# A change to a kernel

A Trainium2 kernel in raw Bass. Each change is traced through the code before it is run; then its result is given, and at the end why.

## The inputs

From the reference program:

~~~python
D_MODEL = 2048
BATCH = 1
SEQ = 512
DEPTH = 1
CHUNK = 64
D_MIX = D_MODEL
ATTN_WIDTH = D_MIX // 2
SSD_WIDTH = D_MIX - ATTN_WIDTH
ATTN_HEAD_DIM = 128
ATTN_Q_HEADS = ATTN_WIDTH // ATTN_HEAD_DIM
ATTN_KV_HEADS = 2
ROPE_THETA = 500000.0
ROPE_PARTIAL_DIV = 4
IDX_HEADS = 16
IDX_HEAD_DIM = 64
IDX_TOPK_MAX = 256
Q_BLOCK = 128
SSD_HEAD_DIM = 64
SSD_HEADS = SSD_WIDTH // SSD_HEAD_DIM
SSD_GROUPS = 4
SSD_HEADS_PER_GROUP = SSD_HEADS // SSD_GROUPS
SSD_STATE = 128
SSD_CONV = 4
SSD_CHUNK = CHUNK
SSD_XBC_WIDTH = SSD_WIDTH + 2 * SSD_GROUPS * SSD_STATE
DEEPNORM_ALPHA = (2.0 * DEPTH) ** 0.25
DEEPNORM_BETA = (8.0 * DEPTH) ** -0.25
LN_EPS = 1e-5
RMS_EPS = 1e-5
IN_WIDTHS = (
    ATTN_Q_HEADS * ATTN_HEAD_DIM,
    ATTN_KV_HEADS * ATTN_HEAD_DIM,
    ATTN_KV_HEADS * ATTN_HEAD_DIM,
    ATTN_WIDTH,
    IDX_HEADS * IDX_HEAD_DIM,
    IDX_HEAD_DIM,
    IDX_HEADS,
    SSD_WIDTH,
    SSD_XBC_WIDTH,
    SSD_HEADS,
)
IN_TOTAL = sum(IN_WIDTHS)
VALUE_COL = 2
def setup_inputs(seed=0):
    out = dict(first_inputs(seed))
    for name, value in second_inputs(seed + 1).items():
        if name != "x":
            out[name + "_2"] = value
    return out
def setup_inputs(seed=0):
    import zlib
    import numpy as np
    out = dict(_drawn_inputs(seed))
    spreads = {}
    factors = {'conv_b': 7.585,
     'ln_b': 3.834,
     'norm1_g_2': 5.291,
     'gm_norm_g_2': 8.0,
     'gm_bs_2': 4.269,
     'q_norm_g_2': 8.0,
     'k_norm_g_2': 8.0,
     'out_norm_g_2': 6.091,
     'norm2_g_2': 4.954,
     'b_group_2': 8.0,
     'b_route_2': 8.0}
    for name, (base, spread) in spreads.items():
        noise = np.random.default_rng([zlib.crc32(name.encode()), seed]).standard_normal(out[name].shape)
        drawn = base * np.exp(spread * noise) if base else spread * noise
        out[name] = __import__('jax').numpy.asarray(drawn.astype(out[name].dtype))
    for name, factor in factors.items():
        out[name] = (out[name] * factor).astype(out[name].dtype)
    return out
~~~

## The kernel

This version passes the check below. Parts that the changes do not touch are left out, as marked.

~~~python
import concourse.bass as bass
from concourse import mybir
from contextlib import ExitStack
import numpy as np
F32 = mybir.dt.float32
I32 = mybir.dt.int32
ALU = mybir.AluOpType
ACT = mybir.ActivationFunctionType
AX = mybir.AxisListType
P = 128
S = 512
D = 2048
TT = S // P
KD = D // P
BLK = 64
NE, NG, EPG, DE = 32, 4, 8, 256
NOVER = 16
KEPT, TWINS = 3, 2
TWIN_AT = (10, 18)
NST = NE + TWINS
NCOL = NST + NOVER + 2
# ... lines 22 to 40 left out
TURN_OF.update({n: n for n in range(NST, NCOL)})
def host_constants():
# ... lines 43 to 53 left out
    parts = {
        "ident": (p == f),
# ... lines 56 to 66 left out
        "pick_no": (tok[:, None, :] + np.array([1.0, 1.0 + S])[None, :, None]).reshape(P, 2 * TT),
        "half_off": p // BLK - 2.0,
        "row_no": p,
        "nowhere": 4.0 * S * 8 + 2.0 * p,
# ... lines 71 to 73 left out
        "turn_no": np.broadcast_to(np.array([TURN_OF[c] for c in range(NCOL)], np.float32)[None, :], (P, NCOL)),
# ... lines 75 to 86 left out
    def do(self, ins, sem=None, value=None):
        if sem is None:
            self.n += 1
            ins.then_inc(self.own, 1)
            self.last = (self.own, self.n)
        else:
            if value is None:
                value = self.counts[sem.name] = self.counts.get(sem.name, 0) + 1
            ins.then_inc(sem, 1)
            self.last = (sem, value)
    def settle(self):
        self.eng.wait_ge(*self.last)
def program(nc, a, out):
    ctx = ExitStack()
    with ctx:
        def sb(name, shape, dt=F32):
            return ctx.enter_context(nc.sbuf_tensor(name, shape, dt))
        sems = {}
        def sem(name):
            if name not in sems:
                sems[name] = ctx.enter_context(nc.semaphore(name))
            return sems[name]
# ... lines 109 to 112 left out
        RA = sb("RA", [P, 10240])
        RG = sb("RG", [P, 6144])
        cst = sb("cst", [P, CONST.shape[1]])
        C = {k: cst[:, i:j] for k, (i, j) in COLS.items()}
        ident = C["ident"]
        ps = [ctx.enter_context(nc.psum_tensor(f"bank{i}", [P, 512], F32)) for i in range(8)]
# ... lines 119 to 153 left out
        kiT = sb("kiT", [P, S])[:, :]
# ... lines 155 to 180 left out
        def tri(part, j):
            return part[:, off[j]:off[j] + S - P * j]
        hsq = RA[:, 5376:5888].rearrange("p (t e) -> p t e", t=TT)
        gate = RG[:, 4096:6144]
        gate2 = RA[:, 7680:8704]
        gtmp = RA[:, 2048:2560]
        homes = [RX[:, 0:4096], RX[:, 4096:8192], RG[:, 0:4096], RW[:, 0:4096], RW[:, 4096:8192], RM[:, 0:4096], RM[:, 4096:8192], RH[:, 0:4096], RH[:, 4096:8192]]
        pieces = [x[:, 2048 * s:2048 * s + 2048] for x in homes for s in range(2)]
        GATE0, UP0, GATE1, UP1, DOWN0, DOWN1 = range(6)
        def half_in(n):
            return pieces[n % PIECES].rearrange("p (j n) -> p j n", j=8)
        def half_out(n):
            return pieces[n % PIECES]
        xg = [RA[:, b:b + 1024] for b in (2048, 3072, 8704)]
        xgx = [x.rearrange("p (q j) -> p j q", j=8) for x in xg]
        xgT = [RG[:, 4096 + 1024 * u:4096 + 1024 * (u + 1)].rearrange("p (j h s) -> p j h s", j=8, h=2) for u in range(2)]
        yb = [RA[:, 1024 * u:1024 * u + 1024] for u in range(2)]
        xmul = RA[:, 4096:5120].rearrange("p (j h s) -> p j h s", j=8, h=2)
        GUs = [RA[:, 5632 + 256 * u:5888 + 256 * u] for u in range(2)]
        SGt = [RA[:, 5120 + 128 * u:5248 + 128 * u].rearrange("p (m s) -> p m s", m=2) for u in range(2)]
        hb = [RA[:, 5376 + 128 * u:5504 + 128 * u].rearrange("p (m s) -> p m s", m=2) for u in range(2)]
        Hh = RH[:, :].rearrange("p (t h q j) -> p t h j q", t=TT, h=2, j=8)
# ... lines 203 to 208 stand in the diff
        flat = SM[:, :, :].rearrange("p t e -> p (t e)")
        t1, Gm = flat[:, 0:256], flat[:, 256:384]
        dtb = sb("dtb", [P, 16])
        alog = sb("alog", [P, 16])
        dsk = sb("dsk", [P, 16])
        packrow = sb("packrow", [108, P])
        pack = sb("pack", [P, 108])
        dtx = RA[:, 9984:10048].rearrange("p (t h) -> p t h", t=TT)
        dmx = RA[:, 10048:10112].rearrange("p (t h) -> p t h", t=TT)
        dna = RA[:, 10112:10176].rearrange("p (t h) -> p t h", t=TT)
        dt_ = sb("dt_", [P, TT, 16])
        dtA = sb("dtA", [P, TT, 16])
        ea = alog
        nacum = sb("nacum", [P, TT, 16])
        tot = sb("tot", [P, TT, 16])
        dec = sb("dec", [P, TT, 16])
        eac = sb("eac", [P, TT, 16])
        cdec = sb("cdec", [P, TT, 16])
        ss = sb("ss", [P, 32])
# ... lines 228 to 236 left out
        MV = sb("MV", [P, 6, KD])
# ... lines 238 to 263 left out
        e2v = sb("e2v", [P, TT])
        E1 = RA[:, 6512:6640].rearrange("p (t e) -> p t e", t=TT)
        E2 = RA[:, 6640:6768].rearrange("p (t e) -> p t e", t=TT)
        EM = RA[:, 6768:6896].rearrange("p (t e) -> p t e", t=TT)
        E12 = RA[:, 6512:6768].rearrange("p (k t e) -> p k t e", k=2, t=TT)
        prod = RA[:, 7200:7456].rearrange("p (k t e) -> p k t e", k=2, t=TT)
        cnt = RA[:, 7456:7680].rearrange("p (e n) -> p e n", n=7)
        passed = RA[:, 6144:6200].rearrange("p (m n) -> p m n", n=7)
        over_of = RA[0:1, 6400:6400 + NOVER * NE].rearrange("p (b e) -> p b e", e=NE)
        spent = [x[:, :, :].rearrange("p t h -> p (t h)") for x in (dt_, dtA, nacum, tot)]
        nbk, bend = spent[2][:, 0:NE], spent[2][:, NE:2 * NE]
        rank_, full64, slot, blk = (spent[3][:, 8 * n:8 * n + 8] for n in range(4))
        twin, dyn, upto_e, held = (RA[:, b:b + NE] for b in (7344, 7376, 7408, 7200))
        later = spent[3][:, 32:64]
        per_e = RA[:, 7232:7328].rearrange("p (v e) -> p v e", v=3)
        dots = RG[:, 4096:4864].rearrange("p (v m e) -> p v m e", v=3, e=NE)
        E8 = RA[:, 6512:6768].rearrange("p (m e) -> p m e", e=NE)
        dot = RA[:, 7200:7224].rearrange("p (v m) -> p v m", v=3)
        perm_of, permf = RA[:, 6512:6544], RA[:, 6544:6545]
        permi = sb("permi", [P, 1], I32)
# ... lines 284 to 290 stand in the diff
        first_rs = cdec[:, 0, 0:KEPT]
        found = RA[:, 7456:7456 + 3 * NCOL].rearrange("p (v b) -> p v b", v=3)
        slot_w, slot_rs = found[:, 1], found[:, 2]
        turn_of, is_later, pick_dest = (RA[:, 7620 + 8 * n:7628 + 8 * n] for n in range(3))
        OSB = RA[:, 0:1024].rearrange("p (m s) -> p m s", m=8)
        wab = sb("wab", [P, 2 * TT])
        blke = RA[0:1, 6912:6912 + NOVER]
        blki = sb("blki", [1, NOVER], I32)
        nbi = sb("nbi", [1, 1], I32)
        IDX = [sb(f"IDX{u}", [P, 1], I32) for u in range(2)]
        ODX = [sb(f"ODX{u}", [P, 2], I32) for u in range(2)]
        WDX = [sb(f"WDX{u}", [P, 2]) for u in range(2)]
        SDX = [sb(f"SDX{u}", [P, 1]) for u in range(2)]
        rows_d = nc.dram_tensor("rows_d", (TT * 16, P), F32, kind="Internal").ap()
        gates_d = nc.dram_tensor("gates_d", (2, D), F32, kind="Internal").ap()
        res_d = nc.dram_tensor("res_d", (S, D), F32, kind="Internal").ap()
        go_d = nc.dram_tensor("go_d", (P, 3, NOVER + 2), I32, kind="Internal").ap()
        slot_d = nc.dram_tensor("slot_d", (P, 3, NOVER + 2), F32, kind="Internal").ap()
        w_in, w_out, w_in2, w_out2 = a["w_in"][0], a["w_out"][0], a["w_in_2"][0], a["w_out_2"][0]
# ... lines 310 to 343 left out
        landed = [0, 0, 0, 0]
        slots_in_turn = [0, 1, 2, 3]
        for c, ch in enumerate(chunks):
            for q in loading(c, slots_in_turn[len(loads):len(loads) + len(quarters(c))]):
                s = slots_in_turn[len(loads)]
                landed[s] += 32 if ch[0] in ("small", "out2") else 16
                load_of[c, q] = (s, landed[s])
# ... lines 351 to 360 left out
        def left(c, name):
            if c in FAST_TAIL:
                if name[0] == "S":
# ... lines 364 to 367 left out
            if name[0] == "S":
# ... lines 369 to 447 left out
        def plan_inside(c):
            for kt in range(KD):
# ... lines 450 to 505 left out
                if t in LOGITS_AT:
                    for r in range(2):
                        plan(("S", LOGITS_AT[t], r), 4 + r)
# ... lines 509 to 549 left out
        def filled(eng, key):
            b, n = use[key]
            eng.wait_ge(bank_full[b], n + 1)
            return ps[b]
# ... lines 554 to 567 left out
        def column(n):
            return BLOCKS[n][1] if n < NST else n
# ... lines 570 to 573 left out
        landed_dense = [0] * 14 + landed
# ... lines 575 to 580 left out
        def _(sp):
# ... lines 582 to 605 left out
            ident_cols = slice(*COLS["ident"])
            sp.dma_start(ident, a["const"][:, ident_cols]).then_inc(sem("ident_landed"), 16)
# ... lines 608 to 673 left out
            for w in range(2):
                sp.wait_ge(sem(f"xg_landed{w}"), 16)
# ... lines 676 to 696 left out
            with sp.Fori(0, NOVER // 4) as i:
                with sp.If(i * 4 < over):
                    for w in range(4):
# ... lines 700 to 702 left out
                        sp.wait_ge(sem("half_up"), i * 4 + (NST + OVER_FREED[w]))
                        sp.dma_start(pieces[at[GATE0]], wgv[0][e]).then_inc(piece_landed[at[GATE0]], 16)
                        sp.dma_start(pieces[at[UP0]], wuv[0][e]).then_inc(piece_landed[at[UP0]], 16)
                        sp.wait_ge(sem("up_done"), i * 4 + (NST + OVER_FREED[w]))
                        sp.dma_start(pieces[at[GATE1]], wgv[1][e]).then_inc(piece_landed[at[GATE1]], 16)
                        sp.dma_start(pieces[at[UP1]], wuv[1][e]).then_inc(piece_landed[at[UP1]], 16)
                        sp.wait_ge(sem("down_done"), i * 4 + (NST + OVER_FREED[w]))
# ... lines 710 to 712 left out
        def _(pool):
# ... lines 714 to 752 left out
            def gather(w, index):
                pool.indirect_dma_start(out=xg[w], out_offset=None, in_=res_rows, in_offset=bass.IndirectOffsetOnAxis(ap=index, axis=0),
                                        bounds_check=2 * S - 1, oob_is_err=False).then_inc(sem(f"xg_landed{w}"), 16)
            def write(w, index):
                pool.indirect_dma_start(out=out_rows, out_offset=bass.IndirectOffsetOnAxis(ap=index, axis=0), in_=yb[w], in_offset=None,
                                        bounds_check=2 * S - 1, oob_is_err=False).then_inc(sem(f"y_added{w}"), 16)
            def add(w, index):
                pool.indirect_dma_start(out=out_rows, out_offset=bass.IndirectOffsetOnAxis(ap=index, axis=0), in_=yb[w], in_offset=None,
                                        bounds_check=2 * S - 1, oob_is_err=False, compute_op=ALU.add).then_inc(sem(f"y_added{w}"), 16)
# ... lines 762 to 768 left out
            for b in range(NST):
# ... lines 770 to 776 left out
                write(b % 2, first_gi[:, column(b):column(b) + 1])
                if b + 3 < NST + 2:
                    gather(b % 3, gi[:, column(b + 3):column(b + 3) + 1])
                if b:
                    pool.wait_ge(sem(f"y_added{1 - b % 2}"), 32 * ((b + 1) // 2))
                add(b % 2, later_gi[:, column(b):column(b) + 1])
                if b == 1:
                    for n, table in enumerate((gi, first_gi, later_gi)):
                        pool.dma_start(go_d[:, n, :], table[:, NST:NCOL]).then_inc(sem("over_stored"), 16)
                    for n, table in enumerate((slot_w, held_back, slot_rs)):
                        pool.dma_start(slot_d[:, n, :], table[:, NST:NCOL]).then_inc(sem("over_stored"), 16)
            with pool.Fori(0, NOVER // 4) as i:
                with pool.If(i * 4 < over):
                    for w in range(4):
# ... lines 791 to 795 left out
                        pool.dma_start(SDX[u][:, :], slot_d[:, 2, bass.ds(i * 4 + (w + 2), 1)], allow_slow_non_contiguous=True).then_inc(sem(f"wd_landed{u}"), 16)
                        pool.wait_ge(sem("y_taken"), i * 4 + (NST + 1 + w))
# ... lines 798 to 800 left out
                        pool.wait_ge(sem(f"y_added{1 - u}"), i * 64 + (16 * NST + 32 * ((w + 1) // 2)))
# ... lines 802 to 805 left out
        def _(pe):
            def claim(key):
# ... lines 808 to 810 left out
                return ps[b]
# ... lines 812 to 815 left out
            def transposes(key, srcs):
                bk = claim(key)
                for n, src in enumerate(srcs):
                    ins = nc.tensor.transpose(bk[0:src.shape[1], n * P:n * P + src.shape[0]], src, ident[0:src.shape[0], 0:src.shape[0]])
# ... lines 820 to 839 left out
            def logits(u):
# ... lines 841 to 845 left out
                for r in range(2):
                    key = ("S", u, r)
# ... lines 848 to 861 left out
            def zbank(h, j):
                bk = ps[use["Z", h, (0, 1, 2, 1)[j]][0]]
                return bk[:, 384:512] if j == 3 else bk[:, 0:S - P * j]
            def scores(h):
# ... lines 866 to 871 left out
                for j in (0, 1, 3, 2):
                    ins = nc.tensor.matmul(zbank(h, j), kT2[:, h, j * P:(j + 1) * P], qT2[:, h, j * P:S], start=j != 3, stop=True, skip_group_check=True)
                    if j != 1:
                        full(ins, ("Z", h, (0, 1, 2, 1)[j]))
            def log_a(h):
                pe.wait_ge(sem("fail_ready"), h + 1)
                for j in (0, 1, 3, 2):
                    bk = zbank(h, j)
                    n = S - P * j
                    for jj in range(j, 4):
                        nc.tensor.matmul(bk[:, (jj - j) * P:n], C["neg_from"] if jj == j else C["neg_ones"], tri(SPall, jj),
                                         start=False, stop=False, skip_group_check=True)
                    ins = nc.tensor.matmul(bk[:, 0:P], ident, C["not_before"], start=False, stop=True, skip_group_check=True)
# ... lines 885 to 1027 left out
            def project_seven(c):
                token_major = chunks[c][5]
                kt = 0
                for n, (name, factor, q, _) in enumerate(SEVEN):
# ... lines 1032 to 1034 left out
                    if factor[0] == "S":
# ... lines 1036 to 1042 left out
                    for k in range(half):
                        for j in range(2):
                            part, tile = slice(256 * j, 256 * j + 256), slice(j * P, j * P + P)
                            x, y = (a[:, k, tile], b[:, k, :]) if token_major else (b[:, k, tile], a[:, k, :])
                            ins = nc.tensor.matmul(bk[:, part], x, y, start=name not in ("M2", "M3") and k + j == 0, stop=k == half - 1, skip_group_check=True)
# ... lines 1048 to 1057 left out
            def project_tiles(c, between):
                act = {"out": M, "out2": yT}.get(chunks[c][0], X)
                kk = chunks[c][4]
                for j in range(4):
# ... lines 1062 to 1065 left out
                    for q in quarters(c):
# ... lines 1067 to 1070 left out
                        for k in range(8):
                            kt = 8 * h + k
                            ka = (kt + 8) % KD if c == LAST_OUT else kt
                            ins = nc.tensor.matmul(bk[:, 256 * n:256 * n + 256], act[:, ka, j * P:(j + 1) * P], quarter(c, q)[:, k, :],
                                                   start=q == (0, 0) and k == 0, stop=kt == kk - 1, skip_group_check=True)
# ... lines 1076 to 1095 left out
            def route_first():
                bk = claim("LT")
                pe.wait_ge(sem("router_folded"), 1)
                for k in range(8):
                    pe.wait_ge(*freed(("hR", k)))
                    lo = 64 * (k % 2)
                    ins = nc.tensor.matmul(bk[lo:lo + 36, :], WR[:, k, :], XP[:, k, :], start=k < 2, stop=False, skip_group_check=True)
                ins.then_inc(sem("first_routed"), 1)
            def route_rows(tt):
                bk = ps[use["LT"][0]]
                for q in range(2):
                    pe.wait_ge(*freed(("hS", tt, q)))
                for j in range(8):
                    lo = 64 * (j % 2)
                    ins = nc.tensor.matmul(bk[lo:lo + 36, tt * P:(tt + 1) * P], WR[:, 8 + j, :], XS[tt % 2][:, j, :], start=False, stop=tt == 3 and j >= 6,
                                           skip_group_check=True)
# ... lines 1112 to 1190 left out
            for x in range(2):
                bk = claim(("LTT", x))
                rows = slice(64 * x, 64 * x + 36)
                for tt in range(TT):
                    ins = nc.tensor.transpose(bk[:, tt * 36:(tt + 1) * 36], LTs[rows, tt * P:(tt + 1) * P], ident[rows, rows])
                full(ins, ("LTT", x))
            bk = claim("rank")
            pe.wait_ge(sem("choice_ready"), 1)
            nc.tensor.matmul(bk[:, 0:P], C["before"], EM.rearrange("p t e -> p (t e)"), start=True, stop=False, skip_group_check=True)
            for s in range(TT):
                ins = nc.tensor.matmul(bk[:, (s + 1) * NE:P + NE].rearrange("p (t e) -> p t e", e=NE), C["ones"],
                                       EM[:, s, :].unsqueeze(1).to_broadcast([P, TT - s, NE]), start=False, stop=s == TT - 1, skip_group_check=True)
            full(ins, "rank")
            bk = claim("slots0")
            pe.wait_ge(sem("first_onehots"), 1)
            for m in range(8):
                ins = nc.tensor.matmul(bk[:, 0:2 * KEPT], OS[:, m, :], BV0[:, m].rearrange("p v b -> p (v b)"), start=m == 0, stop=m == 7)
            full(ins, "slots0")
            pe.wait_ge(sem("first_tables"), 1)
            def slots():
                bk = claim("slots")
                pe.wait_ge(sem("onehots_ready"), 1)
                for back, spots in ((0, OS), (3 * NCOL, OSB)):
                    for m in range(8):
# ... lines 1215 to 1226 stand in the diff
                    for lo, w in ((0, wg), (64, wu)):
                        ins = nc.tensor.matmul(ps[2][lo:lo + 64, 0:256], xgT[u][:, j, h, :], w[:, j, :], start=h + j == 0, stop=h + j == 8)
                ins.then_inc(sem("up_done" if h else "half_up"), 1)
            def turn_gu(u):
                for m in range(2):
                    ins = nc.tensor.transpose(ps[3][:, m * P:(m + 1) * P], GUs[u][:, m * P:(m + 1) * P], ident)
                ins.then_inc(sem("gu_turned"), 1)
            def down(u, m, wd):
                for n in range(2):
                    for half in range(2):
                        ins = nc.tensor.matmul(ps[4 + n][64 * half:64 * half + 64, :], hb[u][:, m, :],
                                               wd[:, 1024 * half + n * 512:1024 * half + (n + 1) * 512], start=m == 0, stop=m == 1)
# ... lines 1239 to 1245 stand in the diff
                    over = pe.value_load(nbi[0:1, 0:1], min_val=0, max_val=NOVER - 1)
                u, pos = b % 2, BLOCKS[b][0]
                pe.wait_ge(sem("xt_ready"), b + 1)
                if b:
                    pe.wait_ge(sem("gu_copied"), b)
                for h in range(2):
                    landed(6 * pos + 2 * h)
                    landed(6 * pos + 2 * h + 1)
                    gate_up(u, h, half_in(6 * pos + 2 * h), half_in(6 * pos + 2 * h + 1))
                if b == 0:
                    slots()
                pe.wait_ge(sem("gu_copied"), b + 1)
# ... lines 1258 to 1264 stand in the diff
                for m in range(2):
                    landed(6 * pos + DOWN0 + m)
                    down(u, m, half_out(6 * pos + DOWN0 + m))
            with pe.Fori(0, NOVER // 4) as i:
                with pe.If(i * 4 < over):
                    for w in range(4):
                        u = w % 2
                        at = OVER_PIECES[w]
                        pe.wait_ge(sem("xt_ready"), i * 4 + (NST + w + 1))
                        pe.wait_ge(sem("gu_copied"), i * 4 + (NST + w))
                        for h in range(2):
                            for n in (at[2 * h], at[2 * h + 1]):
                                pe.wait_ge(piece_landed[n], i * (32 if n >= 12 else 16) + (landed_dense[n] + 16 * (in_static[n] + (2 if w == 3 else 1))))
                            gate_up(u, h, half_in(at[2 * h]), half_in(at[2 * h + 1]))
# ... lines 1279 to 1285 stand in the diff
                            n = at[DOWN0 + m]
                            pe.wait_ge(piece_landed[n], i * (32 if n >= 12 else 16) + (landed_dense[n] + 16 * (in_static[n] + (2 if w == 3 else 1))))
                            down(u, m, half_out(n))
        @block.scalar
        def _(act):
            st = Steps(act, sem("act_done"))
            def fn(dst, src, func, s=None, v=None, **kw):
                st.do(nc.scalar.activation(dst, src, func, **kw), s, v)
            act.dma_start(H[:, :, 0:512], x_rows[:, :, 0:512]).then_inc(sem("ident_landed"), 16)
            for kt in range(1, KD, 2):
                bk = filled(act, ("xT", kt))
                fn(X[:, kt, :], bk[:, :], ACT.Copy, *freed(("xT", kt)))
                if kt == 1:
                    act.wait_ge(sem("ident_landed"), 48)
                    fn(csil[:, :], ccol[:, :], ACT.Silu, sem("csil_ready"))
            def pair(bk):
                return bk[:, :].rearrange("p (t n) -> p t n", t=2)
            def take_product(c, name, dst, func, done=None):
                key = ("P", c, name)
                src = pair(filled(act, key))
# ... lines 1306 to 1315 left out
            def take_post(c):
                kind = chunks[c][0]
                i = c - first[kind]
                for key in posts(c):
# ... lines 1320 to 1329 left out
                    elif kind == "q2":
                        fn(qT2[:, j, :], bk[:, :], ACT.Copy, *freed(key), scale=pack[:, 102:103])
                    elif kind == "k2":
                        fn(kT2[:, j, :], bk[:, :], ACT.Copy, *freed(key), scale=pack[:, 97:98])
            def work(c):
# ... lines 1335 to 1384 left out
                if kind in ("q2", "k2"):
                    act.wait_ge(sem("mean_ready"), ("q2", "k2").index(kind) + 1)
                    fn(rs[:, 0:16], rs[:, 0:16], ACT.Sqrt, sem("root_ready"))
# ... lines 1388 to 1404 left out
            def last_rows():
# ... lines 1406 to 1419 left out
                for u in range(2):
                    fn(xg[u], C["ones"][:, 0:1].to_broadcast([P, 1024]), ACT.Copy, sem("xg_zero"), scale=0.0)
# ... lines 1422 to 1458 left out
                        act.wait_ge(*(freed(("P", c - 1, "M4")) if FAST_OUT.index(c) else (sem("attended"), 8)))
# ... lines 1460 to 1495 left out
            def ssd_first():
                act.wait_ge(sem("cum_ready"), 1)
                fn(eac[:, :, :], nacum[:, :, :], ACT.Exp, scale=-1.0)
                fn(cdec[:, :, :], tot[:, :, :], ACT.Exp)
                fn(dec[:, :, :], dec[:, :, :], ACT.Exp, sem("cum_exp"))
            def ssd_rows():
                fn(packrow[0:64, :], filled(act, "rows")[0:64, 0:P], ACT.Copy, *freed("rows"), scale=-1.0)
# ... lines 1503 to 1514 left out
            def take_gated():
                for ct in range(8):
                    fn(M[:, 8 + ct, :], filled(act, ("ZT", ct))[:, :], ACT.Copy, *freed(("ZT", ct)), scale=pack[:, 80 + ct:81 + ct])
# ... lines 1518 to 1546 left out
            def weigh(h):
                if h:
                    filled(act, ("O", h - 1))
                for j, made in ((0, 1), (1, 3), (3, 3), (2, 4)):
                    act.wait_ge(sem("log_a_ready"), 4 * h + made)
                    bk = ps[use["Z", h, (0, 1, 2, 1)[j]][0]]
                    src = bk[:, 384:512] if j == 3 else bk[:, 0:S - P * j]
# ... lines 1554 to 1559 left out
            def take_head(h):
                key = ("yT", h)
                ct = (h + 4) % 8
                fn(yT[:, h, :], filled(act, key)[:, :], ACT.Copy, *freed(key), scale=pack[:, 88 + ct:89 + ct])
            def va_root():
                act.wait_ge(sem("mean_ready"), 3)
                fn(rs[:, 0:16], rs[:, 0:16], ACT.Sqrt, sem("root_ready"))
# ... lines 1567 to 1570 left out
            def gated2():
                act.wait_ge(sem("mean_ready"), 4)
                fn(rs[:, 0:16], rs[:, 0:16], ACT.Sqrt, sem("root_ready"))
# ... lines 1574 to 1667 left out
            def standard_row(tt):
# ... lines 1669 to 1671 left out
                fn(H[:, tt, :], H[:, tt, :], ACT.Identity, sem("standard_row"), scale=rs[:, tt:tt + 1], bias=mv[:, tt, 0:1])
# ... lines 1673 to 1678 left out
            def normal_row(tt):
# ... lines 1680 to 1682 left out
                fn(XR[tt], H[:, tt, :], ACT.Copy, sem("xn_tile"), scale=ss[:, 8 + tt:9 + tt])
            def take_hidden(tt):
                for q in (2, 3):
                    key = ("hT", tt, q)
                    bk = filled(act, key)
                    for k in range(4):
                        kt = 4 * q + k
                        fn(X[:, kt, tt * P:(tt + 1) * P], bk[:, k * P:(k + 1) * P], ACT.Identity, *(freed(key) if k == 3 else (None, None)),
                           scale=G1[:, kt:kt + 1], bias=MV[:, 0, kt:kt + 1])
# ... lines 1692 to 1707 left out
            def copy_gu(u):
                nc.scalar.activation(GUs[u], ps[2][:, 0:256], ACT.Copy).then_inc(sem("gu_copied"), 1)
            def silu_gate(u):
                nc.scalar.activation(SGt[u], ps[3][:, 0:256].rearrange("p (m x s) -> p m x s", m=2, x=2)[:, :, 0, :], ACT.Silu).then_inc(sem("silu_gate"), 1)
            for b in range(NST):
# ... lines 1713 to 1719 left out
            with act.Fori(0, NOVER // 4) as i:
                with act.If(i * 4 < over):
                    for w in range(4):
                        u = w % 2
                        act.wait_ge(sem("up_done"), i * 4 + (NST + w + 1))
                        copy_gu(u)
                        act.wait_ge(sem("gu_turned"), i * 4 + (NST + w + 1))
                        silu_gate(u)
            fours = (over + 3) // 4
            for u in range(2):
                act.wait_ge(sem(f"y_added{u}"), fours * 64 + 16 * NST)
                act.wait_ge(sem(f"xg_landed{1 + u}"), fours * 32 + 16 * 12)
            act.sem_inc(sem("scattered"), 1)
        @block.vector
        def _(dve):
            v = nc.vector
            st = Steps(dve, sem("dve_done"))
            def tt_(dst, x, y, op, s=None, n=None):
                st.do(v.tensor_tensor(dst, x, y, op), s, n)
            def ts(dst, x, s1, s2, op0, op1=None, s=None, n=None):
                if op1 is None:
                    st.do(v.tensor_scalar(dst, x, s1, None, op0), s, n)
                else:
                    st.do(v.tensor_scalar(dst, x, s1, s2, op0, op1), s, n)
# ... lines 1744 to 1748 left out
            def mod_steps(n):
                for _ in range(n):
# ... lines 1751 to 1753 left out
                    if kt == 0:
                        if s:
                            filled(dve, ("mod", vec - 1))
                        ts(macc, mring[:, s % 2, :], csil[:, kt:kt + 1], None, ALU.mult, s=mod_used)
# ... lines 1758 to 1764 left out
            def mod_take(vec):
                key = ("mod", vec)
                bk = filled(dve, key)
                if vec in (3, 4):
                    shape = "p (h b j) -> p h b j"
                    own = per(C["own32"].unsqueeze(1).to_broadcast([P, 2, 32]), [P, 2, 32, 8])
                    modm = macc[:, 0:S].rearrange(shape, h=2, j=8)
# ... lines 1772 to 1774 left out
                else:
                    modm = macc[:, 0:S].rearrange("p (b k) -> p b k", k=KD)
# ... lines 1777 to 1784 left out
            def time_steps():
                tt_(dtx[:, :, :], SM[:, :, 80:96], dtb[:, :].unsqueeze(1).to_broadcast([P, TT, 16]), ALU.add)
                st.settle()
                ts(dmx[:, :, :], dtx[:, :, :], 0.0, None, ALU.max)
# ... lines 1789 to 1793 left out
            def take_sums():
                bk = filled(dve, "cum")
                ts(nacum[:, :, :].rearrange("p t h -> p (t h)"), bk[:, 0:64], -1.0, None, ALU.mult)
# ... lines 1797 to 1799 left out
            def index_sums(part):
                for m in part:
# ... lines 1802 to 1808 left out
                    if hd == 0:
                        ts(BIAS[i], r, w, None, ALU.mult, s=sem("relu_used"))
# ... lines 1811 to 1814 left out
            def choose(round_):
# ... lines 1816 to 1818 left out
                if round_ == 0:
                    ts(BIAS[0], C["late_chunk"], NEG, None, ALU.mult)
# ... lines 1821 to 1834 left out
            def shift_row(tt):
                st.do(v.bn_aggr(mv[:, tt, :], bst[:, tt, :, :].rearrange("p c s -> p (c s)")))
                st.settle()
                ts(rs[:, tt:tt + 1], mv[:, tt, 1:2], 1e-5, None, ALU.add)
                st.settle()
                st.do(v.reciprocal(rs[:, tt:tt + 1], rs[:, tt:tt + 1]), sem("var_ready"))
# ... lines 1841 to 1851 left out
            def take_hidden(tt):
                for q in (0, 1):
                    key = ("hT", tt, q)
                    bk = filled(dve, key)
                    for k in range(4):
                        kt = 4 * q + k
                        ts(X[:, kt, tt * P:(tt + 1) * P], bk[:, k * P:(k + 1) * P], G1[:, kt:kt + 1], MV[:, 0, kt:kt + 1], ALU.mult, ALU.add,
# ... lines 1859 to 2036 left out
            ts(pack[:, 102:103], pack[:, 96:97], float(DH) ** -0.5, None, ALU.mult)
# ... lines 2038 to 2051 left out
            def inv_mean(dst, src, n, eps, s):
                ts(dst, src, 1.0 / n, eps, ALU.mult, ALU.add)
                st.settle()
                st.do(v.reciprocal(dst, dst), s)
            def work(c):
                kind = chunks[c][0]
                i = c - first[kind]
                if kind == "xbc":
                    for j in range(4):
# ... lines 2061 to 2071 left out
                        ts(y, bk[:, :], pack[:, 48 + e:49 + e], pack[:, 64 + e:65 + e], ALU.mult, ALU.add)
                        for k in (1, 2, 3):
                            st.settle()
                            stt(y[:, k:S], bk[:, 0:S - k], pack[:, 16 * (3 - k) + e:16 * (3 - k) + e + 1], y[:, k:S], ALU.mult, ALU.add)
                        st.settle()
                        dve.sem_inc(sem("conv_done"), 1)
                elif kind == "small":
# ... lines 2079 to 2082 left out
                    ts(wi[:, :, :], SM[:, :, 64:80], 1.0 / 32, None, ALU.mult)
# ... lines 2084 to 2098 left out
                elif kind in ("q2", "k2"):
# ... lines 2100 to 2105 left out
                    dve.wait_ge(sem("root_ready"), n + 1)
# ... lines 2107 to 2209 left out
            def logits(u):
# ... lines 2211 to 2215 left out
                for r in range(2):
                    key = ("S", u, r)
                    bk = filled(dve, key)
                    st.do(v.tensor_tensor_reduce(out=Pb[u % 2][:, r, 0:nk], in0=bk[:, 0:nk], in1=BIAS[i], scale=float(DH) ** -0.5,
                                                 scalar=-3e38, op0=ALU.add, op1=ALU.max, accum_out=mx[:, u % 2, r:r + 1]), *freed(key))
                st.settle()
                ts(nm[:, u % 2, 0:2], mx[:, u % 2, 0:2], -1.0, None, ALU.mult, s=sem("max_ready"))
            def normalise(u):
                nk = (HALVES[u][1] + 1) * P
                dve.wait_ge(sem("exp_done"), u + 1)
                st.do(v.reciprocal(rc[:, u % 2, 0:2], sm[:, u % 2, 0:2]))
# ... lines 2227 to 2250 left out
            def zbank(h, j):
                bk = filled(dve, ("Z", h, (0, 1, 2, 1)[j]))
                return bk[:, 384:512] if j == 3 else bk[:, 0:S - P * j]
            def negative_abs(h):
                if h:
                    dve.wait_ge(sem("log_a_ready"), 4 * h)
                for j in (0, 1, 3, 2):
                    ts(tri(SPall, j), zbank(h, j), 0.0, None, ALU.max)
# ... lines 2259 to 2294 left out
            def va_scale():
                dve.wait_ge(sem("root_ready"), 3)
# ... lines 2297 to 2300 left out
            def gate_spatial():
# ... lines 2302 to 2317 left out
                dve.wait_ge(sem("root_ready"), 4)
# ... lines 2319 to 2461 left out
            st.do(v.reciprocal(pg[:, :], pg[:, :]))
# ... lines 2463 to 2483 left out
            ts(later, C["block_no"][:, 0:NE], KEPT - 0.5, None, ALU.is_gt)
# ... lines 2485 to 2489 left out
            ranks = bk[:, 0:P].rearrange("p (t e) -> p t e", t=TT)
            st.settle()
            tt_(prod, E12, ranks.unsqueeze(1).to_broadcast([P, 2, TT, NE]), ALU.mult)
            st.settle()
            st.do(v.tensor_reduce(rank_[:, :].rearrange("p (k t) -> p k t", k=2), prod, AX.X, ALU.add))
            st.settle()
            spots = OS.rearrange("p m (h s) -> p m h s", h=2)
            spot_no = C["block_no"].unsqueeze(1).unsqueeze(1).to_broadcast([P, 8, 2, BLK])
            tt_(spots, rank_[:, :].unsqueeze(2).unsqueeze(2).to_broadcast([P, 8, 2, BLK]), spot_no, ALU.is_equal, sem("first_onehots"))
            tt_(cnt, per(bk[:, P:P + NE], [P, NE, 7]), C["thresholds"][:, 1:8].unsqueeze(1).to_broadcast([P, NE, 7]), ALU.is_gt, *freed("rank"))
            dve.wait_ge(*freed("rank"))
            st.settle()
            st.do(v.tensor_reduce(nbk[:, :], cnt, AX.X, ALU.add))
            def index_columns(found, lo, hi, out):
                cols = slice(lo, hi)
                ts(fsc[:, cols], found, 0.0, C["nowhere"], ALU.is_equal, ALU.mult)
                ts(fgo[:, cols], found, S + 0.5, -2.0 * S, ALU.is_gt, ALU.mult)
                st.settle()
                stt(fsc[:, cols], found, 2.0, fsc[:, cols], ALU.mult, ALU.add)
# ... lines 2509 to 2520 stand in the diff
            st.do(v.tensor_tensor_scan(upto_e, C["ones"][:, 0:NE], twin, 0.0, ALU.mult, ALU.add))
            st.do(v.tensor_reduce(full64[:, :], passed, AX.X, ALU.add))
            st.settle()
            stt(twin, upto_e, TWINS + 0.5, twin, ALU.is_le, ALU.mult)
            stt(slot[:, :], full64[:, :], -float(BLK), rank_[:, :], ALU.mult, ALU.add)
            st.settle()
            tt_(dyn, nbk, twin, ALU.subtract)
            ts(upto_e, upto_e, float(TWINS), None, ALU.min)
            st.settle()
            st.do(v.tensor_tensor_scan(bend, C["ones"][:, 0:NE], dyn, 0.0, ALU.mult, ALU.add))
            ts(held, upto_e, upto_e[:, NE - 1:NE], -1.0, ALU.subtract, ALU.mult)
            st.settle()
            tt_(held, held, later, ALU.mult)
            tt_(dyn, bend, dyn, ALU.subtract)
            st.settle()
            tt_(held, held, C["block_no"][:, 0:NE], ALU.add)
            stt(nbk, upto_e, -2.0, dyn, ALU.add, ALU.subtract)
            st.settle()
            stt(per_e[:, 0], upto_e, KEPT - 1.0, held, ALU.add, ALU.subtract)
# ... lines 2540 to 2542 left out
            stt(dyn, dyn, NST - 1.0, twin, ALU.add, ALU.subtract)
# ... lines 2544 to 2556 left out
            def by_chunk(x):
                return x.rearrange("p (h j) -> p j h", h=2)
            def take_turned(w, taken):
                for n in range(2):
                    part = slice(4 * n, 4 * n + 4)
                    ins = v.tensor_tensor(xmul[:, part], ps[n][:, :].rearrange("p (j h s) -> p j h s", j=4, h=2),
                                          per(by_chunk(G2[:, :])[:, part], [P, 4, 2, BLK]), ALU.mult)
                ins.then_inc(sem("t_taken"), 1)
                dve.wait_ge(sem("t_taken"), taken)
                v.tensor_tensor(xgT[w], xmul, per(by_chunk(MV[:, 3, :]), [P, 8, 2, BLK]), ALU.add).then_inc(sem("xt_ready"), 1)
            def hidden(u):
                v.tensor_tensor(hb[u], SGt[u], ps[3][:, 0:256].rearrange("p (m x s) -> p m x s", m=2, x=2)[:, :, 1, :],
                                ALU.mult).then_inc(sem("h_ready"), 1)
            def take_y(u, w, weight, held, parts):
                for n in range(2):
                    part = slice(n * 512, (n + 1) * 512)
                    v.scalar_tensor_tensor(out=yb[u][:, part], in0=ps[4 + n][:, :], scalar=weight, in1=gate2[:, part],
                                           op0=ALU.mult, op1=ALU.mult).then_inc(sem("y_parts"), 1)
                for n in range(2):
                    part = slice(n * 512, (n + 1) * 512)
# ... lines 2577 to 2587 stand in the diff
            tt_(dot[:, 1], dot[:, 1], full64[:, :], ALU.add)
            st.settle()
            tt_(blk[:, :], blk[:, :], dot[:, 1], ALU.add)
            st.settle()
            stt(blk[:, :], full64[:, :], 1.0, blk[:, :], ALU.min, ALU.mult)
            st.settle()
            tt_(blk[:, :], blk[:, :], dot[:, 0], ALU.add)
            st.settle()
            dve.wait_ge(sem("xt_ready"), 1)
            eq, dest, root = BVW[:, :, 1], BVW[:, :, 0], BVW[:, :, 2]
            tt_(eq, per(blk[:, :], [P, 8, NCOL]), C["block_no"][:, 0:NCOL].unsqueeze(1).to_broadcast([P, 8, NCOL]), ALU.is_equal)
            dve.wait_ge(sem("gates_exp"), 2)
            wa, wb = wab[:, 0:TT], wab[:, TT:2 * TT]
            ts(wa, e2v[:, :], 1.0, None, ALU.add)
            st.settle()
            st.do(v.reciprocal(wa, wa))
            st.settle()
            tt_(wa, wa, pg[:, :], ALU.mult)
            tt_(dest, eq, C["turn_no"].unsqueeze(1).to_broadcast([P, 8, NCOL]), ALU.mult)
            tt_(root.rearrange("p (k t) b -> p k t b", k=2), eq.rearrange("p (k t) b -> p k t b", k=2), rs8.unsqueeze(3).to_broadcast([P, 2, TT, NCOL]), ALU.mult)
# ... lines 2608 to 2612 left out
            tt_(is_later[:, TT:2 * TT], turn_of[:, 0:TT], turn_of[:, TT:2 * TT], ALU.is_lt)
            st.settle()
            stt(pick_dest.rearrange("p (k t) -> p k t", k=2), is_later.rearrange("p (k t) -> p k t", k=2), float(S),
                C["pick_no"][:, 0:TT].unsqueeze(1).to_broadcast([P, 2, TT]), ALU.mult, ALU.add)
            st.settle()
            tt_(dest, eq, per(pick_dest, [P, 8, NCOL]), ALU.mult)
            st.settle()
            tt_(eq, eq, per(wab[:, :], [P, 8, NCOL]), ALU.mult)
# ... lines 2621 to 2630 left out
            def overflow():
                tt_(over_of, bend[0:1, :].unsqueeze(1).to_broadcast([1, NOVER, NE]), per(C["block_no"][0:1, 0:NOVER], [1, NOVER, NE]), ALU.is_le)
                st.settle()
                st.do(v.tensor_reduce(blke[:, :], over_of, AX.X, ALU.add))
                st.settle()
                ts(blke[:, :], blke[:, :], NE - 1.0, None, ALU.min)
                st.settle()
                st.do(v.tensor_copy(blki[:, :], blke[:, :]))
                st.do(v.tensor_copy(nbi[:, :], bend[0:1, NE - 1:NE]))
                st.settle()
                dve.sem_inc(sem("over_known"), 1)
            bk = filled(dve, "slots")
            both = bk[:, 0:6 * NCOL].rearrange("p (o v b) -> p o v b", o=2, v=3)
            st.do(v.tensor_copy(found, both[:, 0]))
            st.settle()
            st.do(v.tensor_copy(found[:, :, KEPT:NCOL:2], both[:, 1, :, KEPT:NCOL:2]), *freed("slots"))
            dve.wait_ge(*freed("slots"))
            def tables():
                index_columns(found[:, 0], 0, NCOL, fsc)
# ... lines 2650 to 2665 stand in the diff
                u = b % 2
                if b == OVER_READ:
                    over = dve.value_load(nbi[0:1, 0:1], min_val=0, max_val=NOVER - 1)
                if b == 3:
                    overflow()
                dve.wait_ge(sem("silu_gate"), b + 1)
                hidden(u)
                dve.wait_ge(sem("t_done"), b + 2)
                if b:
                    dve.wait_ge(sem("up_done"), b)
# ... lines 2676 to 2682 stand in the diff
                at = slice(column(b), column(b) + 1)
                take_y(u, b % 3, slot_w[:, at], held_back[:, at], 2 * b)
            with dve.Fori(0, NOVER // 4) as i:
                with dve.If(i * 4 < over):
                    for w in range(4):
                        u = w % 2
                        dve.wait_ge(sem("silu_gate"), i * 4 + (NST + w + 1))
                        hidden(u)
                        dve.wait_ge(sem("t_done"), i * 4 + (NST + w + 2))
                        dve.wait_ge(sem("up_done"), i * 4 + (NST + w))
                        take_turned(1 - u, i * 4 + (NST + w + 2))
                        dve.wait_ge(sem("down_done"), i * 4 + (NST + w + 1))
# ... lines 2695 to 2701 stand in the diff
        "w_gate_2", "w_up_2", "w_down_2"]
def kernel(**inputs):
    import concourse.bacc as bacc
    from concourse.bass_utils import run_bass_kernel_spmd as run
    nc = bacc.Bacc("TRN2", target_bir_lowering=False, num_devices=1)
    arrays, args = {}, {}
    for name in _INS:
        arr = np.ascontiguousarray(inputs[name])
        arrays[f"in_{name}"] = arr
        args[name] = nc.dram_tensor(f"in_{name}", arr.shape, mybir.dt.from_np(arr.dtype), kind="ExternalInput").ap()
    arrays["in_const"] = CONST
    args["const"] = nc.dram_tensor("in_const", CONST.shape, F32, kind="ExternalInput").ap()
    out = nc.dram_tensor("out_0", (1, S, D), F32, kind="ExternalOutput").ap()
    program(nc, args, out)
    r = run(nc, [arrays], core_ids=[0])
    return r.results[0]["out_0"]
~~~

## The check

Each version is built for the chip and then run in the instruction-level simulator with its race detector on. The run must end, and the outputs must be finite and agree with the reference within bounds. A version can fail by a data race, a semaphore race, a deadlock, NaN or inf, wrong values, a read of memory that it has not written, or a refusal by the build. The simulator fills memory that was never written with NaN and refuses most reads of bytes that still belong to an earlier tile. The race detector takes semaphore waits and drains, with what follows from them, as order. Queue order serves between TensorE's matmuls and transposes, except in the row-tile case below; on another engine it does not order a compute instruction's write after an earlier compute instruction's read, whatever the distance. It also counts as data races, when nothing orders them, two engines on one PSUM bank and 32-partition quadrant, reads included; two matmuls from different row tiles of one tiling mode into one bank and quadrant; and two Pool instructions in which different Q7 cores both read or both write the same 16 partitions, the cores being counted from each operand's start partition. A wait on an engine's compute instruction covers its earlier compute instructions. Most reads of SBUF or PSUM bytes last written under another tensor's name are refused, padding included.

## Change 1, to the kernel above

~~~diff
--- before.py
+++ after.py
@@ -203,6 +203,7 @@
         XP = RM[:, 4096:8192].rearrange("p (k t) -> p k t", k=8)
         XS = [RA[:, b:b + 1024].rearrange("p (j t) -> p j t", j=8) for b in (6144, 8704)]
         LTs = RA[:, 9728:10240]
+        root_diag = [RA[:, 9728 + 128 * u:9856 + 128 * u] for u in range(2)]
         OS = RA[:, 8704:9728].rearrange("p (m s) -> p m s", m=8)
         BVW = RA[:, 4096:4096 + 24 * NCOL].rearrange("p (m v b) -> p m v b", m=8, v=3)
         SM = sb("SM", [P, TT, 96])
@@ -284,7 +285,7 @@
         BV0 = RA[:, 10144:10144 + 16 * KEPT].rearrange("p (m v b) -> p m v b", m=8, v=2)
         fsc = RA[:, 6200:6200 + NCOL]
         fgo = RA[:, 6260:6260 + NCOL]
-        not_later, is_first = RA[:, 6320:6320 + NCOL], RA[:, 6144:6144 + NCOL]
+        not_later = RA[:, 6320:6320 + NCOL]
         gi = spent[0][:, 0:NCOL].bitcast(I32)
         first_gi, later_gi = (x[:, :, :].rearrange("p t h -> p (t h)")[:, 0:NCOL].bitcast(I32) for x in (dtA, dec))
         held_back = eac[:, :, :].rearrange("p t h -> p (t h)")[:, 0:NCOL]
@@ -1215,12 +1216,13 @@
                         ins = nc.tensor.matmul(bk[:, back:back + 3 * NCOL], spots[:, m, :], BVW[:, m].rearrange("p v b -> p (v b)"),
                                                start=m == 0, stop=m == 7, skip_group_check=True)
                 full(ins, "slots")
-            def turn(w, scaled, taken):
-                pe.wait_ge(sem("xg_scaled"), scaled)
+            def turn(w, landed, u, rooted, taken):
+                pe.wait_ge(sem(f"xg_landed{w}"), landed)
+                pe.wait_ge(sem("root_ready"), rooted)
                 if taken is not None:
                     pe.wait_ge(sem("t_taken"), taken)
                 for j in range(8):
-                    ins = nc.tensor.transpose(ps[j // 4][:, (j % 4) * P:(j % 4 + 1) * P], xgx[w][:, j, :], ident)
+                    ins = nc.tensor.matmul(ps[j // 4][:, (j % 4) * P:(j % 4 + 1) * P], xgx[w][:, j, :], root_diag[u], start=True, stop=True, skip_group_check=True)
                 ins.then_inc(sem("t_done"), 1)
             def gate_up(u, h, wg, wu):
                 for j in range(8):
@@ -1239,7 +1241,7 @@
                 ins.then_inc(sem("down_done" if m else "half_down"), 1)
             def landed(n):
                 pe.wait_ge(piece_landed[n % PIECES], landed_dense[n % PIECES] + 16 * (n // PIECES + 1))
-            turn(0, 1, None)
+            turn(0, 16, 0, 1, None)
             for b in range(NST):
                 if b == OVER_READ:
                     pe.wait_ge(sem("over_known"), 1)
@@ -1258,7 +1260,7 @@
                 if b:
                     pe.wait_ge(sem("h_ready"), b)
                 turn_gu(u)
-                turn((b + 1) % 3, b + 2, b + 1)
+                turn((b + 1) % 3, 16 * ((b + 1) // 3 + 1), 1 - u, b + 2, b + 1)
                 pe.wait_ge(sem("h_ready"), b + 1)
                 if b:
                     pe.wait_ge(sem("y_taken"), b)
@@ -1279,7 +1281,7 @@
                         pe.wait_ge(sem("gu_copied"), i * 4 + (NST + w + 1))
                         pe.wait_ge(sem("h_ready"), i * 4 + (NST + w))
                         turn_gu(u)
-                        turn(2 - u, i * 4 + (NST + w + 2), i * 4 + (NST + w + 1))
+                        turn(2 - u, i * 32 + 16 * (12 + (w + 1) // 2), 1 - u, i * 4 + (NST + w + 2), i * 4 + (NST + w + 1))
                         pe.wait_ge(sem("h_ready"), i * 4 + (NST + w + 1))
                         pe.wait_ge(sem("y_taken"), i * 4 + (NST + w))
                         for m in range(2):
@@ -2509,12 +2511,15 @@
                 st.settle()
                 stt(out, fsc[:, cols], C["half_off"], fgo[:, cols], ALU.add, ALU.add)
                 st.settle()
+            def root_on_diagonal(u, root):
+                ts(root_diag[u], ident, root, None, ALU.mult, s=sem("root_ready"))
             bk = filled(dve, "slots0")
             index_columns(bk[:, 0:KEPT], 0, KEPT, gi[:, 0:KEPT])
             dve.sem_inc(sem("first_tables"), 1)
             st.do(v.tensor_copy(first_rs, bk[:, KEPT:2 * KEPT]), *freed("slots0"))
             dve.wait_ge(*freed("slots0"))
-            st.settle()
+            for u in range(2):
+                root_on_diagonal(u, first_rs[:, u:u + 1])
             tt_(passed, per(rank_[:, :], [P, 8, 7]), C["thresholds"][:, 1:8].unsqueeze(1).to_broadcast([P, 8, 7]), ALU.is_ge)
             stt(twin, nbk, 1.0, later, ALU.min, ALU.mult)
             st.settle()
@@ -2577,11 +2582,6 @@
                     dve.wait_ge(sem("y_parts"), parts + n + 1)
                     ins = v.scalar_tensor_tensor(out=yb[u][:, part], in0=xg[w][:, part], scalar=held, in1=yb[u][:, part], op0=ALU.mult, op1=ALU.add)
                 ins.then_inc(sem("y_taken"), 1)
-            def scale(w, landed, by):
-                dve.wait_ge(sem(f"xg_landed{w}"), landed)
-                v.tensor_scalar(xg[w], xg[w], by, None, ALU.mult).then_inc(sem("xg_scaled"), 1)
-            scale(0, 16, first_rs[:, 0:1])
-            scale(1, 16, first_rs[:, 1:2])
             dve.wait_ge(sem("t_done"), 1)
             take_turned(0, 1)
             stt(blk[:, :], full64[:, :], 1.0, dot[:, 2], ALU.is_equal, ALU.mult)
@@ -2650,16 +2650,12 @@
                 st.do(v.tensor_copy(gi[:, KEPT:NCOL], fsc[:, KEPT:NCOL]))
                 st.settle()
                 dve.sem_inc(sem("tables_ready"), 1)
-                ts(held_back, slot_rs, 1e-20, None, ALU.max)
                 ts(fgo, found[:, 0], S + 0.5, 16.0 * S, ALU.is_gt, ALU.mult)
                 ts(not_later, found[:, 0], S + 0.5, 16.0 * S, ALU.is_lt, ALU.mult)
-                ts(is_first, found[:, 0], S + 0.5, None, ALU.is_lt)
-                st.settle()
-                st.do(v.reciprocal(held_back, held_back))
+                ts(held_back, found[:, 0], S + 0.5, None, ALU.is_lt)
+                st.settle()
                 tt_(first_gi, fsc, fgo, ALU.add)
                 tt_(later_gi, fsc, not_later, ALU.add)
-                st.settle()
-                tt_(held_back, held_back, is_first, ALU.mult)
                 st.settle()
                 dve.sem_inc(sem("tables_ready"), 1)
             for b in range(NST):
@@ -2676,7 +2672,7 @@
                 take_turned(1 - u, b + 2)
                 if b == 0:
                     tables()
-                scale((b + 2) % 3, 16 * ((b + 2) // 3 + 1), first_rs[:, 2:3] if b == 0 else slot_rs[:, column(b + 2):column(b + 2) + 1])
+                root_on_diagonal(u, first_rs[:, 2:3] if b == 0 else slot_rs[:, column(b + 2):column(b + 2) + 1])
                 dve.wait_ge(sem("down_done"), b + 1)
                 if b >= 2:
                     dve.wait_ge(sem(f"y_added{u}"), 32 * (b // 2))
@@ -2695,7 +2691,7 @@
                         dve.wait_ge(sem(f"y_added{u}"), i * 64 + (16 * NST + 32 * (w // 2)))
                         dve.wait_ge(sem(f"wd_landed{u}"), i * 96 + 48 * (w // 2 + 1))
                         take_y(u, 1 + u, WDX[u][:, 0:1], WDX[u][:, 1:2], i * 8 + (2 * NST + 2 * w))
-                        scale(1 + u, i * 32 + (16 * 12 + 16 * (w // 2 + 1)), SDX[u][:, 0:1])
+                        root_on_diagonal(u, SDX[u][:, 0:1])
 _INS = ["x", "w_in", "w_out", "conv_w", "conv_b", "dt_bias", "a_log", "d_skip", "ssd_norm_w", "ln_g", "ln_b", "c_2",
         "w_mod_2", "b_mod_2", "mod_layer_2", "norm1_g_2", "w_in_2", "gm_norm_g_2", "gm_ws_2", "gm_bs_2", "q_norm_g_2",
         "k_norm_g_2", "out_norm_g_2", "w_out_2", "norm2_g_2", "w_group_2", "b_group_2", "w_route_2", "b_route_2",
~~~

### Trace

1. The hunks, in order.
   - `root_diag`: two [128,128] views of RA at columns 9728..9856 and 9856..9984, over `LTs`.
   - `is_first` goes; `not_later` stays.
   - PE `turn`: the wait on `xg_scaled` becomes waits on `xg_landed{w}` and `root_ready`. The transpose against `ident` becomes a matmul against `root_diag[u]`, still into banks 0 and 1.
   - Three `turn` calls get new counts.
   - DVE: `root_on_diagonal` is added, incrementing `root_ready`. Two calls replace a `st.settle()`.
   - `scale` and its first two calls go, with their DVE waits on `xg_landed`.
   - `tables`: `held_back` becomes the 0/1 flag alone.
   - The static and overflow loops call `root_on_diagonal` in place of `scale`.

2. Algebra of the new matmul. Before, xg was multiplied per slot by its root and then transposed. Now `lhsT = xgx[w][:, j, :]` and `rhs = root_diag[u]` give out[d, s] = xg[s, d] · root[s], the same product. All operands are fp32 in SBUF, N is 128, and the output lies inside one bank. Each of the four 128-column regions of a bank uses `start=True`. That clears bits rather than data, and nothing accumulates there, so the packing holds.

3. Algebra of `held_back`. Before, the residual was (xg·root)·(is_first/root). Now xg is unscaled and the factor is the flag, so the term is the same. `first_gi` and `later_gi` need `fsc`, `fgo` and `not_later`, and the remaining settle sits ahead of them. This closes.

4. Do the bytes of `root_diag` collide? OS ends at 9728 and `dtx` starts at 9984, so the views fit exactly between them. `LTs` was read by the PE transposes into ("LTT", x), which precede rank and slots0 on the PE. The DVE passes `filled(dve, "slots0")` before it writes, so it is ordered after those reads.

5. Does the settle dropped after the `first_rs` copy matter? The copy increments `freed("slots0")`, and `dve.wait_ge(*freed("slots0"))` comes before the diagonal writes read `first_rs`. That wait closes it.

6. Removed DVE waits on `xg_landed`: `take_y` for block b reads xg[b % 3]. The PE waits for that landing in the turn of block b and then increments `t_done`. The DVE waits `t_done >= b + 2` in trip b, which covers turns 0 to b+1. The landing therefore reaches the DVE through the PE. The next gather into that buffer overwrites it after `take_y`; the pool's deciding wait is left out, but the PE read precedes `take_y` through `t_done`.

7. The `xg_landed` counts. For b=0, turn(1, 16·(1//3+1)=16). For b=2, turn(0, 32). For b=33, turn(34 % 3 = 1, 16·12 = 192). In overflow w=0, xg[2] waits 192 for block 35, since blocks 2, 5, ..., 35 make 12 gathers. In overflow w=1, xg[1] waits 16·13 = 208. All agree with the gathers.

8. Overwriting of `root_diag`: trip b writes `root_diag[u]` for block b+2 after `t_done >= b + 2`. The last reader of that parity was turn b. This direction is ordered.

9. The direction from write to read: how many `root_ready` increments does turn t need? On a fresh semaphore block t's diagonal is increment t+1, and `turn(..., b + 2, b + 1)` for block b+1 asks for b+2. The arithmetic suits a semaphore that starts at 0. Does it start at 0? `sem(name)` returns one object per name: `if name not in sems`. The name `root_ready` is already used by the scalar engine. `fn(rs[:, 0:16], rs[:, 0:16], ACT.Sqrt, sem("root_ready"))` runs for q2, for k2, in `va_root` and in `gated2`. The DVE waits for those with n + 1, with 3 and with 4. So the value is at least 4 before the routing begins. `Steps.do` with no value merely adds 1 again. The first diagonal brings it to at least 5.

10. Turn 0: `turn(0, 16, 0, 1, None)` waits `xg_landed0 >= 16` and `root_ready >= 1`. The second is met by the first Sqrt, long before. What else orders the write of `root_diag[0]` before this read? The gather is an index-table consumer. The DVE's `first_tables` increment comes before the copy of `first_rs` and before both `root_on_diagonal` calls. The PE also waits `first_tables` itself, which is the same early point. `t_taken` is None here. No printed wait lies after the diagonal write. The DVE write of 9728..9856 and the PE read of it are therefore unordered, even if the gather's latency usually lets the write win.

11. Turn 1 (b=0) waits `t_taken >= 1`. That follows both diagonal writes on the DVE, and a wait on an engine's compute instruction covers its earlier compute instructions. This one is ordered by luck of position.

12. Turn 2 (b=1) reads `root_diag[0]`. It waits `root_ready >= 3` (met already), `t_taken >= 2`, `gu_copied >= 2` and `h_ready >= 1`. On the DVE, `t_taken` reaches 2 inside `take_turned(1, 2)` of trip b=0. After it come `tables()` and only then `root_on_diagonal(0, first_rs[:, 2:3])`. Nothing waited for covers that write. The PE may multiply block 2 by block 0's roots, so stale values are possible as well as the race.

13. A middle trip, b=10: turn 11 waits `root_ready >= 12`. With four earlier increments this is met once eight diagonals are done, that is blocks 0 to 7. `t_taken >= 11` comes in DVE trip 9, before the diagonal for block 11 in that same trip. The gap persists in every trip from b=1 on, and in overflow, where the wait is likewise short by at least four.

14. Is this a semaphore race instead? The DVE diagonals come after the DVE waited `root_ready` for 4, so the known increments are ordered among themselves. `root_ready >= 1` is met by a definite earlier Sqrt increment. The counts are unambiguous but too small. Any further scalar increment in left-out lines could only raise the value. No wait hangs, since values only run ahead.

15. Weighing. Layout, matmul, residual factor and landing counts hold. The new diagonals are guarded by a semaphore already at 4 or more, so the guard is void. The first place met is turn 0's read of `root_diag[0]` against the DVE write, unordered on every schedule; turn 2 follows, with possible stale numbers. The detector should report the memory race before any output comparison. The forecast is a data race on `root_diag`.

Verdict before the run: it fails with a data race (chance of passing: 3 in 100).

### Result

The version failed with a data race.

~~~text
RaceCondition: Single-core race (core 0)
READ(RA) without proper synchronization with prior op WRITE(RA) which is DVE instruction #1256, but this READ is only synchronized with DVE instructions through #1254.
Prior Instruction I-13437 : DVE TensorScalarPtr wait:S[bank_free5]>=80 out=[dt.float32@RA_set+9728:[[10240, 128], [1, 128]]] in=[dt.float32@cst_set:[[1651, 128], [1, 128]], dt.float32@cdec_set:[[64, 128], [1, 1]]] op0=AluOpType.mult reverse0=False op1=AluOpType.bypass reverse1=False apply_transpose=False is_tensor_scalar_addr=False is_scalar_tensor_tensor=False is_tensor_tensor_scan=False negate_second_output=False  update:S[root_ready]++1
Current Instruction I-6612 :  PE Matmult wait:S[root_ready]>=1 out=[dt.float32@bank0_set:[[512, 128], [1, 128]]] in=[dt.float32@RA_set+9728:[[10240, 128], [1, 128]], dt.float32@RA_set+2048:[[10240, 128], [8, 128]]] start_tensor_calc=True stop_tensor_calc=True tile_size=(128, 128) tile_position=(0, 0) 
~~~

## Trying a fix

Steps 9 and 10 found it: the Matmult I-6612 waits `root_ready` >= 1, already supplied by a Sqrt, and knows DVE only through #1254, while I-13437, DVE #1256, writes RA+9728. The diagonals need their own semaphore, which mends every turn.

~~~diff
--- before.py
+++ after.py
@@ -1219,5 +1219,5 @@
             def turn(w, landed, u, rooted, taken):
                 pe.wait_ge(sem(f"xg_landed{w}"), landed)
-                pe.wait_ge(sem("root_ready"), rooted)
+                pe.wait_ge(sem("root_diag_ready"), rooted)
                 if taken is not None:
                     pe.wait_ge(sem("t_taken"), taken)
@@ -2513,5 +2513,5 @@
                 st.settle()
             def root_on_diagonal(u, root):
-                ts(root_diag[u], ident, root, None, ALU.mult, s=sem("root_ready"))
+                ts(root_diag[u], ident, root, None, ALU.mult, s=sem("root_diag_ready"))
             bk = filled(dve, "slots0")
             index_columns(bk[:, 0:KEPT], 0, KEPT, gi[:, 0:KEPT])
~~~

On a semaphore starting at 0, the diagonal of block t is increment t+1, exactly what turn t awaits, in the static and overflow loops alike. Each is issued a trip before its turn, so no cycle of waits appears. The new name takes the place of `xg_scaled`, so the semaphore total should hold. What remains is a fault hidden behind the race, likely in left-out pool waits or lines reusing 9728 to 9984. Chance of passing: 88 in 100.

The patched version passed the check.

The pass confirms that `root_diag_ready` orders the diagonal writes before the turns' reads in the static loop. In the overflow loop the printed counts give the same order, but nothing printed shows whether the run entered it. The patched version was not run on a chip. The patch cures the fault and keeps the whole change. The forecast's "Each is issued a trip before its turn" is false for turns 0 and 1: both diagonals are written before the loop. Its likely hidden fault was a guess at left-out lines, and none showed.

## Why change 1 failed

The deciding rule comes from the code: `sem(name)` keeps one counter per name, and increments of all phases add up, so a wait for a count names a producer's instruction only if the count includes what other phases have already added. Before the change `xg_scaled` protected these turns: in the printed lines `scale` alone incremented it, and its waits asked for the same counts.

The Trainium skill's architecture page says that engines run in parallel and synchronize only through semaphores, so a chip has the same hazard: a stale or unwritten diagonal gives wrong products. Gather latency and the gate/up matmuls may often hide it there (not run).

The trace in hindsight. Steps 9 and 10 decided it: the reused name, a value of at least 4, and turn 0's wait met early. The hazard of steps 12 and 13 is the same cause in later turns; its stale values were not run separately, and in the patched version turn 2 waits for the third diagonal. The pass also supports the checks of bytes, removed DVE waits and algebra in steps 2 to 8, and the static loop's `xg_landed` counts up to 192; the count of 208 is asked only in the overflow loop and rests on the code. Step 6 left the pool's wait before the next gather to unprinted lines.

To carry over. When a change adds a producer that signals by a named semaphore, search the kernel for every earlier increment of that name. Counts that assume a start at 0 are void if another phase has already raised it.
